# A change to a kernel

A Trainium2 kernel in raw Bass. Each change is traced through the code before it is run; then its result is given, and at the end why.

## The inputs

From the reference program:

~~~python
D_MODEL = 1024
BATCH = 1
SEQ = 256
DEPTH = 1
GRID_W = 64
D_MIX = D_MODEL
HEAD_DIM = 64
N_Q_HEADS = 8
N_KV_HEADS = 2
GQA_GROUP = N_Q_HEADS // N_KV_HEADS
ATTN_W = N_Q_HEADS * HEAD_DIM
KV_W = N_KV_HEADS * HEAD_DIM
LRU_W = D_MIX - ATTN_W
LRU_BLOCKS = 8
LRU_BW = LRU_W // LRU_BLOCKS
LRU_C = 8.0
CONV_W = 4
CONV_PAD_L = 2
ROPE_THETA = 10000.0
ROPE_HALF = HEAD_DIM // 2
Q_BLOCK = 128
N_EXPERTS = 32
TOP_K = 4
D_FF = D_MODEL
SWIGLU_ALPHA = 1.702
SWIGLU_LIMIT = 7.0
MOE_BLOCK = 256
NORM_EPS = 1e-5
IN_W = ATTN_W + 2 * KV_W + 2 * LRU_W
DEPTH_2 = 2
MEM_LEN = 256
N_EVEN = (DEPTH_2 + 1) // 2
N_ODD = DEPTH_2 // 2
EPS = 1e-6
A_HEADS = 4
A_WIDTH = D_MODEL // 2
HEAD_DIM_2 = A_WIDTH // A_HEADS
IDX_HEADS = 16
IDX_DIM = 64
TOPK_MAX = 256
ROPE_THETA_2 = 500000.0
POOL_WINDOWS = (2, 4, 8, 16)
B_WIDTH = D_MODEL - A_WIDTH
POOL_GROUP = B_WIDTH // len(POOL_WINDOWS)
AB_SIZES = (A_WIDTH, A_WIDTH, A_WIDTH, B_WIDTH, IDX_HEADS * IDX_DIM, IDX_HEADS, IDX_DIM)
C_HEADS = 4
def setup_inputs(seed=0):
    out = dict(first_inputs(seed))
    for name, value in second_inputs(seed + 1).items():
        if name != "x":
            out[name + "_2"] = value
    return out
def setup_inputs(seed=0):
    import zlib
    import numpy as np
    out = dict(_drawn_inputs(seed))
    spreads = {}
    factors = {'b_gate': 7.039,
     'b_up': 8.0,
     'b_down': 6.932,
     'norm_cross_2': 8.0,
     'norm_mem_2': 5.876,
     'a_q_norm_2': 8.0,
     'a_k_norm_2': 8.0,
     'conv_b_in_2': 5.544,
     'conv_dw_b_2': 3.117,
     'conv_ln_b_2': 6.406,
     'cross_q_norm_2': 8.0,
     'cross_k_norm_2': 8.0}
    for name, (base, spread) in spreads.items():
        noise = np.random.default_rng([zlib.crc32(name.encode()), seed]).standard_normal(out[name].shape)
        drawn = base * np.exp(spread * noise) if base else spread * noise
        out[name] = __import__('jax').numpy.asarray(drawn.astype(out[name].dtype))
    for name, factor in factors.items():
        out[name] = (out[name] * factor).astype(out[name].dtype)
    return out
~~~

## The kernel

This version passes the check below. Parts that the changes do not touch are left out, as marked.

~~~python
from contextlib import ExitStack
import numpy as np
import concourse.bass as bass
from concourse import mybir
F32 = mybir.dt.float32
I32 = mybir.dt.int32
ALU = mybir.AluOpType
ACT = mybir.ActivationFunctionType
AX = mybir.AxisListType.X
P = 128
T = 256
D = 1024
C = D // P
UNIT = 2048
RING = 12
E = 32
NARROW = 64
# ... lines 18 to 20 left out
NG = FF2 // 256
# ... lines 22 to 24 left out
IDX = 64
INDEX_BANKS = (0, 1, 6, 7)
ROUNDS = 64 // 8
FAR = -3.0e38
TAKEN = -3.4e38
# ... lines 30 to 38 stand in the diff
    AT[_name] = N_UNITS
    N_UNITS += _n
HELD = 8
EARLY = AT["w_out"]
assert EARLY % HELD == 0 and RING == 12
# ... lines 44 to 47 left out
def slot_of(u):
    return u % HELD if u < EARLY else (u - EARLY) % RING
def loads_of(u):
    if u < EARLY:
        return u // HELD + 1
    return (u - EARLY) // RING + 1 + (EARLY // HELD if slot_of(u) < HELD else 0)
# ... lines 54 to 75 left out
RES = {1: 0, 3: 1, 4: 2, 5: 3, 6: 4, 7: 5}
STATS = (0, 2, 3, 5, 7, 9, 11, 13)
DEVS = (0, 2, 4, 8, 10, 12, 14, 16)
SCALED = {0: 0, 2: 1, 3: 2, 4: 3, 5: 4, 6: 5, 7: 6}
UNSCALED = {2: 0, 3: 2, 4: 3, 5: 4, 6: 5, 7: 6}
def stat_bank(n):
# ... lines 82 to 89 stand in the diff
    def mark(self, ins):
        ins.then_inc(self.sem, 1)
        self.n += 1
    def settle(self):
        self.eng.wait_ge(self.sem, self.offset + self.n)
    def link(self, ins):
        self.mark(ins)
        self.settle()
def build(nc, x, mem, stream, vecs, tables, moe_b, b_down, w_router, b_router, mem_kv, out):
    with ExitStack() as ctx:
        def sb(name, shape, dt=F32):
            return ctx.enter_context(nc.sbuf_tensor(name, shape, dt))
        def sem(name):
            return ctx.enter_context(nc.semaphore(name))
        ring = sb("ring", [P, RING, UNIT])
        xT = sb("xT", [P, C, T])
        xn = sb("xn", [P, C, T])
        xg = sb("xg", [P, C, T])
        sq = sb("sq", [P, C, T])
# ... lines 109 to 114 left out
        tsq = sb("tsq", [P, 2, 512])
        tv = sb("tv", [P, 2, 512])
        prob = sb("prob", [P, 2, 2, T])
        pT = sb("pT", [P, 2, 2, T])
        std = sb("std", [P, 512])
        rinv = sb("rinv", [P, 512])
# ... lines 121 to 128 left out
        un = sb("un", [P, 2, T])
# ... lines 130 to 135 left out
        PS = [ctx.enter_context(nc.psum_tensor(f"bank{i}", [P, 512], F32)) for i in range(8)]
# ... lines 137 to 140 left out
        def reg(a, *shape, rows=P):
            n = int(np.prod(shape))
            v = B[0:rows, a:a + n]
            if len(shape) == 2:
                return v.rearrange("p (a b) -> p a b", a=shape[0])
            if len(shape) == 3:
                return v.rearrange("p (a b c) -> p a b c", a=shape[0], b=shape[1])
            return v
        def two(bank):
            return PS[bank][:, :].rearrange("p (a t) -> p a t", a=2)
        def over(ap, n):
            return ap.unsqueeze(1).broadcast_to((P, n, ap.shape[-1]))
# ... lines 153 to 165 left out
        def spare(t, a, *shape):
            v = t[:, :, :].rearrange("p a b -> p (a b)")[:, a:a + int(np.prod(shape))]
            return v.rearrange("p (a b) -> p a b", a=shape[0]) if len(shape) == 2 else v
# ... lines 169 to 177 left out
        G = reg(7680, 2, E + 1)
# ... lines 179 to 186 left out
        GT = reg(8192, T)
# ... lines 188 to 198 left out
        dv = reg(4640, 2, 512)
        up = reg(5664, 4, 272)
# ... lines 201 to 213 left out
        co = [reg(10240, 8, T), reg(2048, 8, T)]
        rmem = reg(12304, T)
        def held(i, a):
            return ring[:, HELD + i, :].rearrange("p (a b) -> p a b", a=a)
        memT = held(0, 8)
# ... lines 219 to 226 stand in the diff
        csg = reg(6400, 2, T)
        ON_PE = (7,)
# ... lines 229 to 236 left out
        kept = {8: (reg(0, UNIT),), 9: (reg(UNIT, UNIT),), 7: (reg(2 * UNIT, UNIT),),
                10: (flat4(prob), flat4(pT)), 11: (flat(tsq), flat(tv))}
        kept_count = 16 * sum(len(parts) for parts in kept.values())
        GATE_BANKS = (4, 5, 6, 7, 0, 1, 4, 5)
        hstd = [std[:, :], prob[:, 0, :, :].rearrange("p b t -> p (b t)"), prob[:, 1, 0, :]]
# ... lines 242 to 256 stand in the diff
            f_sig f_h conv_sig hp_ready diag_ready dwc_mm cross_ready hc_pe hc_dve lnsum_mm lnd_ready lnsq_ready
            lnstd_ready lnz_ready lnsig_ready yc_ready out_stored""".split()
        S = {n: sem(n) for n in names}
        moe_sem_names = """sel_ready selg_ready selT_mm selT_ready xa_mm xgt_ready xs_mm xs_ready y_mm y_ready
            y_zero y_half wscat_mm chain chain2
            g_mm g_ready u_mm u_ready tg_mm tu_mm sig_in sig_ready h_ready""".split()
# ... lines 263 to 265 left out
        block = ctx.enter_context(nc.Block())
        @block.sync
        def _(sp):
# ... lines 269 to 272 left out
            sp.dma_start(xT[:], x).then_inc(S["x_loaded"], 16)
            for u in range(HELD):
                if u == 2:
                    sp.dma_start(ring[:, HELD, :], mem).then_inc(S["mem_loaded"], 16)
# ... lines 277 to 401 left out
        def _(pe):
            def tile(u, t, n=P):
                return ring[:, slot_of(u), t * P:t * P + n]
            def await_unit(u):
                pe.wait_ge(landed[slot_of(u)], 16 * loads_of(u))
            def stationary(u, dst, rhs, ready=None, after=None):
                await_unit(u)
                for m in range(2):
                    for k in range(C):
                        if ready is not None and m == 0:
                            pe.wait_ge(ready[0], ready[1] + k // ready[2] + 1)
                        mm = pe.matmul(dst[:, m, :], tile(u, m * C + k), rhs[:, k, :], start=(k == 0),
                                       stop=(k == C - 1))
                        if after is not None and (m, k) in after:
                            after[m, k]()
                mm.then_inc(S["units_done"], 1)
            def gained(n):
                return S["xg_ready"], C * n, 1
            def normed(n):
                return S["xn_ready"], 4 * SCALED[n], 2
            def stat(n):
                pe.wait_ge(S["ssum_ready"], n + 1)
                for b in range(2):
                    for c in range(2):
                        mm = pe.matmul(PS[stat_bank(n)][:, b:b + 1], sq[:, c, b * P:(b + 1) * P], tb("ones")[:, 0:1],
                                       start=(c == 0), stop=(c == 1))
                if n == 2:
                    pe.wait_ge(S["unsum_ready"], 1)
                    for b in range(2):
                        mm = pe.matmul(PS[stat_bank(n)][:, 2 + b:3 + b], un[:, 0, b * P:(b + 1) * P],
                                       tb("ones")[:, 0:1], start=True, stop=True)
                mm.then_inc(S["stat_mm"], 1)
            def spread(n):
                pe.wait_ge(S["std_ready"], DEVS[n] + (4 if n == 2 else 2))
                for bank, src in ((4, nst), (7, nst2)) if n == 2 else ((stat_bank(n), nst),):
                    for b in range(2):
                        mm = pe.matmul(PS[bank][:, b * P:(b + 1) * P], src[:, b:b + 1].broadcast_to((P, P)),
                                       tb("ident"), start=True, stop=True)
                mm.then_inc(S["stat_mm"], 1)
            def first_unit(n, u, dst):
                stationary(u, dst, xg, gained(n), {(0, 7): lambda: stat(n), (1, 4): lambda: spread(n)})
# ... lines 443 to 668 left out
            def tokens_major(g):
# ... lines 670 to 675 left out
                mm.then_inc(S["tok_mm"], 1)
# ... lines 677 to 692 left out
            def gates_major():
                pe.wait_ge(S["lg_ready"], 3)
                for tk in range(2):
# ... lines 696 to 702 stand in the diff
                gates_major()
# ... lines 704 to 710 stand in the diff
                    mm = pe.matmul(bank[:, tk * P:(tk + 1) * P], selg[:, tk, :], tb("ident"), start=True,
                                   stop=True)
# ... lines 713 to 715 left out
            def pick_tokens(n, w):
                pe.wait_ge(M["sel_ready"], n + 1)
                for tk in range(2):
                    for h in range(2):
                        at = 512 * (h ^ w)
# ... lines 721 to 729 left out
            def scatter_halves(n, part):
                if part == 0:
                    pe.wait_ge(M["y_zero"], n + 1)
                for c in ((0, 4, 1, 5), (2, 6, 3, 7))[part]:
                    rows = slice(NARROW * (c // 4), NARROW * (c // 4 + 1))
# ... lines 735 to 739 left out
            def weights(e, j, kk, h):
                if isinstance(e, int) and j in kept:
                    at = D * kk + 512 * h
                    part = UNIT // len(kept[j])
# ... lines 744 to 840 left out
                def down(j, kk, h):
                    f = 2 * (j - 8) + kk
                    mm = pe.matmul(PS[6 + h][:, :], hT[f // 4][:, f % 4, :], weights(e, j, kk, h),
                                   start=(f == 0), stop=(f == C - 1))
                    if frees and kk == h == 0:
                        mm.then_inc(S["units_done"], 1)
                    return mm
# ... lines 848 to 954 left out
            for j in range(4):
# ... lines 956 to 967 left out
                else:
                    for i in range(4):
                        at = 4 * (j - 2) + i
# ... lines 971 to 988 left out
            await_unit(u)
            pe.wait_ge(S["pooled_ready"], 4)
# ... lines 991 to 993 left out
            def score2(a, bank):
                pe.wait_ge(S["dqn_ready"], 4)
# ... lines 996 to 1000 left out
            def output2(a, bank):
                h = a - 8
                for kb in range(2):
# ... lines 1004 to 1014 stand in the diff
            heads(8, 4, score2, output2, pooled_part)
            for j in range(4):
                part_linear(AT["ab_out"] + j, j, mix, (0, 1, 2, 3), False, (S["o_ready"], 9) if j == 0 else None)
            def cross(l):
                cq, c_o = AT[f"cq{l}"], AT[f"co{l}"]
# ... lines 1020 to 1051 left out
                score(first, two(2)).then_inc(S["score_mm"], 1)
                head_sum(4 * l + 2, PS[5])
                score(first + 1, two(3)).then_inc(S["score_mm"], 1)
# ... lines 1055 to 1060 left out
            def head_sum(p, bank):
                pe.wait_ge(S["cqsum_ready"], p + 1)
                for b in range(2):
                    at = T + 2 * (p % 4) + b
                    mm = pe.matmul(bank[:, at:at + 1], tsq[:, p % 2, b * P:(b + 1) * P],
                                   tb("ones")[:, 0:1], start=True, stop=True)
# ... lines 1067 to 1099 stand in the diff
                if j >= 4:
                    pe.wait_ge(S["hp_ready"], j - 3)
                if j == 0:
                    first_unit(5, AT["conv_in"], two(0))
# ... lines 1104 to 1108 left out
            for t in range(TAPS):
                pe.wait_ge(S["diag_ready"], t + 1)
                for h in range(2):
                    mm = pe.matmul(PS[4 + t % 2][halves[(h + t) % 2], 0:T], diag[halves[h], t % NDIAG, :],
                                   hp[halves[h], c, t:t + T], start=(t < 2), stop=(t == TAPS - 2),
                                   skip_group_check=True)
# ... lines 1115 to 1151 left out
                key_scales(1, 0, 4)
                key_scales(1, 1, 7)
# ... lines 1154 to 1160 stand in the diff
                wide_pass(e, e, True)
                pe.br(f"pe_kept{e}_done")
# ... lines 1163 to 1172 left out
        def _(act):
            chain = Chain(act, S["act_chain"])
            def f(out_, in_, fn, **kw):
                return act.activation(out_, in_, fn, **kw)
            def squares(n, j):
                if n == 0:
                    act.wait_ge(S["x_loaded"], 32)
                elif n == 2:
                    act.wait_ge(S["xmoe_ready"], j + 1)
                else:
                    act.wait_ge(S["res_ready"], 4 * RES[n] + j + 1)
                f(sq[:, 2 * j:2 * j + 2, :], xT[:, 2 * j:2 * j + 2, :], ACT.Square).then_inc(S["sq_ready"], 1)
            def deviation(n, eps):
                if n == 0:
                    act.wait_ge(S["vec_loaded"], 32)
                act.wait_ge(S["stat_mm"], STATS[n] + 1)
                f(nst[:, :], PS[stat_bank(n)][:, 0:2], ACT.Sqrt, scale=1.0 / D, bias=V(eps)).then_inc(S["std_ready"], 1)
            def copy_spread(n):
                act.wait_ge(S["stat_mm"], STATS[n] + 2)
                f(rb[:, :], PS[7 if n == 2 else stat_bank(n)][:, 0:T], ACT.Copy).then_inc(S["rb_ready"], 1)
            def norm(n, eps="eps6"):
                for j in range(4):
                    squares(n, j)
                deviation(n, eps)
                copy_spread(n)
# ... lines 1198 to 1326 left out
            for a in range(8):
# ... lines 1328 to 1335 left out
                if a % 2:
                    act.wait_ge(S["o_mm"], a + 1)
                    f(at1[:, a // 2, :], two(4)[:, 0, :], ACT.Copy).then_inc(S["o_ready"], 2)
            act.wait_ge(S["o_ready"], 8)
            f(sq[:, 0:4, :], at1[:, :, :], ACT.Square).then_inc(S["osq_ready"], 1)
# ... lines 1341 to 1346 left out
            for tk in range(2):
                last = f(exr[:, tk, :], lg[:, tk, 0:E], ACT.Exp, bias=gs[:, tk:tk + 1])
            last.then_inc(S["gex_ready"], 1)
            act.wait_ge(S["std_ready"], DEVS[1] + 2)
            for g in range(4):
                act.wait_ge(S["tok_mm"], g + 1)
                f(xtok[:, g // 2, 512 * (g % 2):512 * (g % 2) + 512], PS[6 + g % 2][:, :], ACT.Identity,
                  scale=nst[:, g // 2:g // 2 + 1])\
# ... lines 1355 to 1362 stand in the diff
                f(xgt, PS[4][:, :], ACT.Copy).then_inc(M["xgt_ready"], 1)
            def copy_xs(n):
                act.wait_ge(M["xs_mm"], nth(n, 0))
                f(xs[:, :, :], PS[5][:, :].rearrange("p (c n) -> p c n", c=4), ACT.Copy).then_inc(M["xs_ready"], 1)
            def widen_xs(n):
# ... lines 1368 to 1373 left out
                f(xw[:, 0:4, NARROW:WIDE], pb[:, :, NARROW:WIDE], ACT.Copy).then_inc(M["xs_ready"], 1)
            def selected(n, bank):
                act.wait_ge(M["selT_mm"], n + 1)
                f(selgT, bank[:, 0:T], ACT.Copy).then_inc(M["selT_ready"], 1)
            def halves(n):
                for kind in range(2):
                    name, dst = (("g", gA), ("u", uA))[kind]
                    act.wait_ge(M[f"{name}_mm"], nth(n, 0))
                    f(dst[0], PS[4 + kind][:, :], ACT.Copy).then_inc(M[f"{name}_ready"], 1)
# ... lines 1383 to 1463 left out
            for j in range(4):
                act.wait_ge(S["units_done"], AT["dk"] + j + 1)
                if j >= 2:
                    act.wait_ge(S["dstat_mm"], j - 1)
                f(tsq[:, j % 2, :], PS[2 + j % 2][:, :], ACT.Square).then_inc(S["dsq_ready"], 1)
                f(dqk[:, 2 * j:2 * j + 2, :], two(2 + j % 2), ACT.Identity, scale=V("ak" if j < 2 else "aq"))\
                    .then_inc(S["dqk_ready"], 1)
                for h in range(4 * j, 4 * j + 4):
                    relu(h)
                if j < 2:
                    act.wait_ge(S["dstat_mm"], j + 1)
                    if j:
                        act.wait_ge(S["dqn_ready"], 1)
                    f(std[:, :], PS[4][:, :], ACT.Sqrt, scale=1.0 / P, bias=V("eps6")).then_inc(S["dstd_ready"], 1)
            act.wait_ge(S["dstat_mm"], 4)
# ... lines 1479 to 1493 stand in the diff
                first = 12 + 4 * l
                def query(j):
                    p = 4 * l + j
                    if j == 0:
                        await_first(cross_norm(l))
# ... lines 1499 to 1505 left out
                    for c in range(2):
                        last = f(cqn[l][:, 2 * j + c, :], src[:, c, :], ACT.Identity,
                                 scale=V(f"cqg{l}", c))
                    last.then_inc(S["cq_raw"], 1)
# ... lines 1510 to 1520 left out
                f(rq[:, 0:6], PS[5][:, T:T + 6], ACT.Sqrt, scale=1.0 / T, bias=V("eps6")).then_inc(S["cqstd_ready"], 1)
                heads(first, 4, rq, lambda a: two(2 + a % 2),
# ... lines 1523 to 1535 stand in the diff
            ffn(0)
            norm(5)
            for h in range(2):
                chain.mark(f(fold[64 * h:64 * (h + 1), :], tb("ident")[64 * h:64 * (h + 1), 64 * h:64 * (h + 1)], ACT.Copy))
            def tap(t):
                f(diag[:, t % NDIAG, :], fold, ACT.Copy, scale=V("dw", ON_PE[0] * TAPS + t))\
                    .then_inc(S["diag_ready"], 1)
            for j in range(8):
                if j == 2:
                    chain.settle()
# ... lines 1546 to 1586 left out
        def _(dve):
# ... lines 1588 to 1590 left out
            def gains(n, j, gain):
                if n == 0:
                    dve.wait_ge(S["x_loaded"], 32)
                elif n == 2:
                    dve.wait_ge(S["xmoe_ready"], j + 1)
                else:
                    dve.wait_ge(S["res_ready"], 4 * RES[n] + j + 1)
                for c in (2 * j, 2 * j + 1):
                    g = gfm[:, c:c + 1] if n == 2 else V(gain, c)
                    ts(xg[:, c, :], xT[:, c, :], g, None, ALU.mult).then_inc(S["xg_ready"], 1)
            def add_squares(n, j):
                dve.wait_ge(S["sq_ready"], 4 * n + j + 1)
                settle()
                if j:
                    o = tt(sq[:, 0:2, :], sq[:, 0:2, :], sq[:, 2 * j:2 * j + 2, :], ALU.add)
                    if j < 3:
                        mark(o)
                    else:
                        o.then_inc(S["ssum_ready"], 1)
# ... lines 1610 to 1622 left out
            def normalize(n):
                dve.wait_ge(S["xg_ready"], C * n + C)
                dve.wait_ge(S["rb_ready"], SCALED[n] + 1)
                for j in range(4):
                    tt(xn[:, 2 * j:2 * j + 2, :], xg[:, 2 * j:2 * j + 2, :], over(rb[:, :], 2), ALU.mult)\
                        .then_inc(S["xn_ready"], 1)
            def scale_first(u, bank, dst, done):
                dve.wait_ge(S["units_done"], u + 1)
                tt(dst, two(bank), over(rb[:, :], 2), ALU.mult).then_inc(done, 1)
# ... lines 1632 to 1639 stand in the diff
                    gains(n, j, gain)
                    add_squares(n, j)
            def heads(first, count, scale, between=None, sparse=False, paired=False):
                def maxima(a):
                    dve.wait_ge(S["score_mm"], a + 1)
# ... lines 1645 to 1649 left out
                    if sparse:
                        src = tv[:, a % 2, :].rearrange("p (b t) -> p b t", b=2)
                        for b in range(2):
                            at = 2 * (a % 4) + b
# ... lines 1654 to 1658 left out
                    if scale is rq:
                        at = 2 * (a % 4)
# ... lines 1661 to 1873 left out
                def spread(v):
                    return v.unsqueeze(3).broadcast_to((P, 4, 1, WIDE) if wide else (P, 4, 2, NARROW))
                gb, ub = (PS[4 + w], PS[5 - w]) if wide else (PS[6], PS[7])
                g_, u_, s_ = ge[w], ue[w], (sg, gA[0])[w]
                def gate():
                    dve.wait_ge(M["tg_mm"], nth(n, w))
                    step.link(tt(cast(g_), cast(gb[:, :]), spread(bias[0]), ALU.add))
                    ts(g_, g_, 7.0, None, ALU.min).then_inc(M["sig_in"], 1)
# ... lines 1882 to 1988 left out
            def add_index(h):
                dve.wait_ge(S["relu_ready"], h + 1)
                for b in range(2):
# ... lines 1992 to 1994 left out
                    else:
                        if b == 0:
                            dve.wait_ge(S["relu_used"], h)
                        last = stt(to, src, iw[:, b, h:h + 1], to, ALU.mult, ALU.add)
                last.then_inc(S["relu_used"], 1)
            def turn_pair(j):
                pair = dqk[:, 2 * j:2 * j + 2, :]
# ... lines 2002 to 2011 left out
                last = tt(pair[low], straight, drot[j][low], ALU.add)
                if j < 2:
                    link(last)
                    last = tt(pair, pair, rinv[:, :].rearrange("p (a t) -> p a t", a=2), ALU.mult)
                last.then_inc(S["dqn_ready"], 1)
            for j in range(4):
                for h in range(4 * j, 4 * j + 4):
                    add_index(h)
                if j:
                    dve.wait_ge(S["dqn_ready"], j)
# ... lines 2022 to 2030 left out
            for rnd in range(ROUNDS):
                for b in range(2):
                    mark(dve.max(m8b[:, b, :], sc[:, b, 0:(b + 1) * P]))
                settle()
                for b in range(2):
# ... lines 2036 to 2042 stand in the diff
            link(tt(w2[:, 3:4, 15:272], w1[:, 3:4, 15:272], w1[:, 3:4, 7:264], ALU.add))
            rc = tb("rcount").rearrange("p (g t) -> p g t", g=4)
            for g in range(4):
                w = w2 if g % 2 else w1
                mark(tt(iqt[:, 0, 16 * g:16 * g + 16], w[:, g, 16:32], rc[:, g, :], ALU.mult))
                link(stt(iqt[:, 1, :], w[:, g, 16:272], 0.5 ** (g + 1), up[:, g, 16:272], ALU.mult, ALU.subtract))
                mark(dve.tensor_copy(w1[:, g, 16:256], iqt[:, 1, 16:256]))
                tt(w1[:, g, 0:16], iqt[:, 0, 16 * g:16 * g + 16], up[:, g, 16:32], ALU.subtract)\
                    .then_inc(S["pooled_ready"], 1)
                dve.wait_ge(S["pooled_ready"], g + 1)
            turn_pair(3)
            dve.wait_ge(S["dstd_ready"], 3)
# ... lines 2055 to 2061 left out
            def cross(l):
# ... lines 2063 to 2075 left out
                        query_scales(6, 8, 2)
                for j in range(3):
# ... lines 2078 to 2103 stand in the diff
            dve.wait_ge(S["pads_ready"], 9)
            def gated(j):
                dve.wait_ge(S["conv_sig"], j + 1)
                stt(hp[:, j, 30:30 + T], two(j % 4)[:, 0, :] if j else un[:, 0, :], V("cin_b", j), csg[:, j % 2, :], ALU.add, ALU.mult)\
# ... lines 2108 to 2111 left out
            last = {}
            for group in ((0, 1), (2, 3), (4, 5, 6)):
                for t in range(TAPS):
                    for c in group:
# ... lines 2116 to 2119 left out
                        else:
                            dve.wait_ge(S["dve_chain"], last[c])
# ... lines 2122 to 2136 left out
            for j in range(4):
                pair = hc[:, 2 * j:2 * j + 2, :]
# ... lines 2139 to 2156 left out
def stationary_units(w):
    n = w.shape[1] // 256
    return w.reshape(C, P, n, 2, P).transpose(2, 1, 3, 0, 4).reshape(n, P, UNIT)
def row_units(w):
    kk = UNIT // w.shape[1]
    n = w.shape[0] // (P * kk)
    return w.reshape(n, kk, P, w.shape[1]).transpose(0, 2, 1, 3).reshape(n, P, UNIT)
def lay_out_stream(a):
# ... lines 2165 to 2173 left out
    for kind, name in enumerate(("lru_wa", "lru_wi")):
# ... lines 2175 to 2200 left out
    put("conv_in", stationary_units(a["conv_w_in_2"][0].reshape(D, 2, C, P).transpose(0, 2, 1, 3)
                                    .reshape(D, 2 * D)))
    put("conv_out", stationary_units(a["conv_w_out_2"][0]))
    for l in range(2):
        put(f"ck{l}", stationary_units(a["cross_wk_2"][l]))
# ... lines 2206 to 2218 stand in the diff
    def put(name, m):
        v[:, VAT[name]:VAT[name] + m.shape[1]] = m
    for name, value in (("norm1", a["norm1_g"][0]), ("norm2", a["norm2_g"][0]), ("final", a["final_g"]),
                        ("mix0", a["norm_mix_2"][0]), ("mix1", a["norm_mix_2"][1]),
# ... lines 2223 to 2287 left out
    gate, up = (a[n][0].reshape(E, 2, 4, P) for n in ("b_gate", "b_up"))
# ... lines 2289 to 2308 left out
~~~

## The check

Each version is built for the chip and then run in the instruction-level simulator with its race detector on. The run must end, and the outputs must be finite and agree with the reference within bounds. A version can fail by a data race, a semaphore race, a deadlock, NaN or inf, wrong values, a read of memory that it has not written, or a refusal by the build. The simulator fills memory that was never written with NaN and refuses most reads of bytes that still belong to an earlier tile.

## Change 1, to the kernel above

~~~diff
--- before.py
+++ after.py
@@ -30,9 +30,9 @@
 PLAN = [("lru_x", 2), ("q", 2), ("lru_w", 1), ("lru_gate", 2), ("kv", 1), ("cv0", 4), ("ck0", 4),
         ("w_out", 4), ("moe", 12 * E),
         ("iqa", 2), ("ikiw", 1), ("iqb", 2), ("dk", 2), ("dq", 2), ("u", 2), ("dv", 2), ("pool", 1), ("ab_out", 4),
-        ("cq0", 4), ("co0", 4), ("ffn0", 3 * NG),
+        ("cq0", 4), ("co0", 4), ("ffn0", 3 * NG + 1),
         ("conv_in", 8), ("ck1", 4), ("cv1", 4), ("conv_out", 4),
-        ("cq1", 4), ("co1", 4), ("ffn1", 3 * NG)]
+        ("cq1", 4), ("co1", 4), ("ffn1", 3 * NG + 1)]
 AT = {}
 N_UNITS = 0
 for _name, _n in PLAN:
@@ -82,8 +82,11 @@
     return 4 if n == 1 else 6
 def cross_norm(l):
     return 3 + 3 * l
-def ffn_gate_unit(g):
-    return 3 * g - 1 if g else 0
+JOBS = 2 * NG - 2
+LINKED = JOBS + 12
+PARTS = (4, 4, 3)
+def halves_of(v):
+    return PARTS[v % 3]
 class Chain:
     def __init__(self, eng, sem, offset=0):
         self.eng, self.sem, self.offset, self.n = eng, sem, offset, 0
@@ -219,8 +222,24 @@
         kst = [held(1, 8), ckn[1]]
         vst = [held(2, 2), cvt[1]]
         memn = held(3, 8)
-        fh = [reg(512 * s, 2, T) for s in range(2)]
-        fs = [reg(1024 + 512 * s, 2, T) for s in range(2)]
+        fh = reg(0, 2 * NG, T)
+        fs = [reg(7680 + 512 * s, 2, T) for s in range(2)]
+        tx = [reg(5632 + 512 * i, 4, P) for i in range(4)]
+        job_sets = [reg(8704, 3, 512), reg(10240, 3, 512), spare(xg, 0, 3, 512), spare(sq, 0, 3, 512)]
+        down_sets = [reg(a, 3, 512) for a in (8704, 10240, 5632, 7168)]
+        copied = [reg(11776 + 256 * s, 2, P) for s in range(2)]
+        outer = [reg(12288 + P * s, P) for s in range(2)]
+        down_part = reg(11776, 5, P)
+        def quarter(t, kn):
+            return t[:, 0:kn * P].rearrange("p (k t) -> p k t", k=kn)
+        th_ = [[quarter(t, kn) for t in ts_] for kn, ts_ in zip(PARTS, (
+            (tsq[:, 0, :], tsq[:, 1, :], tv[:, 0, :]),
+            (tv[:, 1, :], prob[:, 0, :, :].rearrange("p b t -> p (b t)"), prob[:, 1, :, :].rearrange("p b t -> p (b t)")),
+            (pT[:, 0, :, :].rearrange("p b t -> p (b t)"), pT[:, 1, :, :].rearrange("p b t -> p (b t)"), rinv)))]
+        def hidden(p):
+            return fh[:, 8 * p:8 * p + 2 * PARTS[p], :]
+        def weight_set(i):
+            return job_sets[i % 4] if i < JOBS else down_sets[(i - JOBS) % 4]
         hp = reg(0, 8, 286)
         hc = reg(2304, 8, T)
         yc = reg(4352, 8, T)
@@ -242,15 +261,15 @@
         landed = [sem(f"landed{s}") for s in range(RING)]
         names = """x_loaded vec_loaded consts_loaded router_loaded mem_loaded bd_loaded pads_ready units_done
             sq_ready unsum_ready stat_mm std_ready xn_ready res_ready dve_chain act_chain
-            xg_ready ssum_ready rb_ready un_ready down_mm
+            xg_ready ssum_ready rb_ready un_ready wsum_ready tsum_ready quad_mm quad_copied comb_ready
             lam_exp lx_ready xc_ready qraw_ready qsq_ready vk_ready lgate_ready hstat_mm hstd_ready rot_mm
             qn_ready lru_mm lru_ev lgsq_ready m_ready mult_ready lru_ready
             score_mm nmax_ready exp_done probs_ready pT_mm pT_ready o_mm o_ready
             osq_ready ostat_mm ostd_ready mixed_ready cv_mm
             rout_mm lg_ready gex_ready mask_ready cnt_mm flag_ready tok_mm tok_ready
-            gt_mm gt_ready moe_mm xmoe_ready kept_loaded
+            moe_mm xmoe_ready kept_loaded
             iq_ready irot_in iqn_ready iw_ready iscore_mm relu_ready relu_used
-            dqk_ready dsq_ready dstat_mm dstd_ready drot_in dqn_ready dv_ready u_ready pooled_ready pool_mix
+            dqk_ready dsq_ready dstat_mm dstd_ready drot_in dqn_ready uv_ready pooled_ready
             msq_ready mstat_mm mstd_ready memn_ready ck_raw cksq_ready kstd_ready krec_ready kb_mm kn_ready
             cv_ready k_spilled v_spilled kv_back mem_back ksum_mm cq_raw cqsq_ready cqstat_mm cqstd_ready
             cksum_ready cqsum_ready
@@ -696,7 +715,7 @@
                     for r in range(P // E):
                         mm = pe.matmul(PS[7][E * r:E * (r + 1), tk * P:(tk + 1) * P], G[:, tk, 0:E], tb("ident"),
                                        start=True, stop=True)
-                mm.then_inc(S["gt_mm"], 1)
+                mm.then_inc(S["tok_mm"], 1)
             def first_tokens():
                 pe.wait_ge(S["tok_ready"], 4)
                 pick_tokens(0, 0)
@@ -704,7 +723,7 @@
                 preload((4, 5))
                 turn_tokens(0, 0)
                 preload((6, 7))
-                pe.wait_ge(S["gt_ready"], 1)
+                pe.wait_ge(S["tok_ready"], 5)
             def select_T(n, frees, bank):
                 pe.wait_ge(M["selg_ready"], n + 1)
                 for tk in range(2):
@@ -1004,11 +1023,11 @@
                     mm = pe.matmul(bank[:, 0, :], dv[:, kb, h * P:(h + 1) * P], pT[:, a % 2, kb, :],
                                    start=(kb == 0), stop=(kb == 1))
                 return mm
-            pe.wait_ge(S["dv_ready"], 2)
+            pe.wait_ge(S["uv_ready"], 4)
             def pooled_part(a):
                 j = a - 8
                 if j == 0:
-                    pe.wait_ge(S["pool_mix"], 4)
+                    pe.wait_ge(S["uv_ready"], 8)
                 elif j >= 2:
                     pe.wait_ge(S["nmax_ready"], a + 1)
                 part_linear(AT["ab_out"] + j, j, mix, (4, 5, 6, 7), True, None)
@@ -1067,33 +1086,76 @@
                 mm.then_inc(S["cqstat_mm"], 1)
             def ffn(l):
                 first, n = AT[f"ffn{l}"], cross_norm(l) + 1
-                at = [first]
-                for g in range(NG):
-                    for kind in range(2):
-                        bank = 4 + 2 * (g % 2) + kind
-                        if g >= 2:
-                            pe.wait_ge(S["f_h"], NG * l + g - 1)
-                        if g == kind == 0:
-                            first_unit(n, at[0], two(bank))
-                        else:
-                            stationary(at[0], two(bank), xn, normed(n) if g == 0 else None)
-                        at[0] += 1
-                    if g:
-                        down(l, g - 1, at)
-                down(l, NG - 1, at)
-            def down(l, g, at):
-                u = at[0]
-                at[0] += 1
-                await_unit(u)
-                pe.wait_ge(S["f_h"], NG * l + g + 1)
-                for m in range(C):
-                    for kk in range(2):
-                        mm = pe.matmul(PS[m // 2][:, (m % 2) * T:(m % 2 + 1) * T], tile(u, kk * C + m),
-                                       fh[g % 2][:, kk, :], start=(g == 0 and kk == 0 and m % 2 == 0),
-                                       stop=(g == NG - 1 and kk == 1), skip_group_check=True)
-                    if g == NG - 1 and m % 2 and m < C - 1:
-                        mm.then_inc(S["down_mm"], 1)
-                mm.then_inc(S["units_done"], 1)
+                def products(i, u, kn, x, sums, regions, names, opens=False, closes=False):
+                    ws = weight_set(i)
+                    old = {(k, t): x[:, kn * k:kn * (k + 1), P * t:P * (t + 1)] for k in range(2) for t in range(2)}
+                    weights_ = {"A11": 0, "A12": kn, "D": C, "A22": C + kn}
+                    use = {1: ("A11", old[0, 0]), 2: ("A12", old[1, 0]), 3: (2, old[1, 1]), 4: ("A22", sums[3]),
+                           5: (0, sums[0]), 6: (1, sums[1]), 7: ("D", sums[2])}
+                    for p in names:
+                        a, b = use[p]
+                        for k in range(kn):
+                            lhs = ws[:, a, k * P:(k + 1) * P] if isinstance(a, int) else tile(u, weights_[a] + k)
+                            mm = pe.matmul(regions[p], lhs, b[:, k, :], start=opens and p == names[0] and k == 0,
+                                           stop=closes and p == names[-1] and k == kn - 1, skip_group_check=True)
+                    return mm
+                def piece(bank, r):
+                    return PS[bank][:, r * P:(r + 1) * P]
+                stationary(first, two(4), xg, gained(n), {(0, 7): lambda: stat(n), (1, 4): lambda: spread(n)})
+                stationary(first + 1, two(5), xn, normed(n))
+                def job_bank(i):
+                    return 4 + (i + 2) % 4
+                def job_regions(i):
+                    return {p: piece(job_bank(i), r) for p, r in ((1, 0), (2, 0), (5, 1), (3, 1), (7, 2), (4, 2), (6, 3))}
+                def job_first(i):
+                    if i >= 2:
+                        pe.wait_ge(S["f_h"], NG * l + i // 2)
+                    else:
+                        pe.wait_ge(S["tsum_ready"], 4 * l + 1)
+                    pe.wait_ge(S["wsum_ready"], LINKED * l + i + 1)
+                    products(i, first + 2 + i, 4, xn, tx, job_regions(i), (1, 5, 7, 6), opens=True)\
+                        .then_inc(S["quad_mm"], 1)
+                def job_rest(i):
+                    pe.wait_ge(S["comb_ready"], JOBS * l + i + 1)
+                    products(i, first + 2 + i, 4, xn, tx, job_regions(i), (2, 3, 4), closes=True)\
+                        .then_inc(S["units_done"], 1)
+                def down_regions(j):
+                    x, y = 2 * j, 2 * j + 1
+                    at = {p: piece(x, r) for p, r in ((5, 0), (1, 1), (7, 2), (6, 3))}
+                    at.update({p: piece(y, r) for p, r in ((2, 0), (3, 1), (4, 2))})
+                    return at
+                def down(v, names):
+                    j, p = v // 3, v % 3
+                    b = th_[p]
+                    kn = PARTS[p]
+                    turned = hidden(p)[:, 0:kn, P:T]
+                    return products(JOBS + v, first + 2 * NG + v, kn, hidden(p), (turned, b[0], b[1], b[2]),
+                                    down_regions(j), names, opens=p == 0, closes=p == 2)
+                def down_first(v):
+                    if v < 3:
+                        pe.wait_ge(S["tsum_ready"], 4 * l + 2 + v)
+                    pe.wait_ge(S["wsum_ready"], LINKED * l + JOBS + v + 1)
+                    mm = down(v, (5, 1, 7, 6))
+                    if v % 3 == 2:
+                        mm.then_inc(S["quad_mm"], 1)
+                def down_rest(v):
+                    down(v, (2, 3, 4)).then_inc(S["units_done"], 1)
+                job_first(0)
+                for i in range(1, JOBS):
+                    job_first(i)
+                    job_rest(i - 1)
+                down_first(0)
+                down_first(1)
+                job_rest(JOBS - 1)
+                down_rest(0)
+                down_rest(1)
+                for v in range(2, 9):
+                    down_first(v)
+                    down_rest(v)
+                for v in range(9, 12):
+                    down_first(v)
+                for v in range(9, 12):
+                    down_rest(v)
             cross(0)
             ffn(0)
             for j in range(8):
@@ -1154,7 +1216,7 @@
             output_linear(AT["conv_out"], yc, (S["yc_ready"], 0, 1), spread_keys_again)
             cross(1)
             ffn(1)
-            assert AT["ffn1"] + 3 * NG == N_UNITS
+            assert AT["ffn1"] + 3 * NG + 1 == N_UNITS
             pe.br("pe_done")
             for e, here in kept_from:
                 pe.bass.switch_bb(f"pe_wide{e}", parent=here)
@@ -1355,8 +1417,8 @@
                     .then_inc(S["tok_ready"], 1)
             def first_tokens():
                 copy_picked(0, 0)
-                act.wait_ge(S["gt_mm"], 1)
-                f(GT[:, :], PS[7][:, 0:T], ACT.Copy).then_inc(S["gt_ready"], 1)
+                act.wait_ge(S["tok_mm"], 5)
+                f(GT[:, :], PS[7][:, 0:T], ACT.Copy).then_inc(S["tok_ready"], 1)
                 copy_xs(0)
             def copy_picked(n, w):
                 act.wait_ge(M["xa_mm"], nth(n, w))
@@ -1479,15 +1541,15 @@
             f(rq[:, :], PS[5][:, 0:8], ACT.Sqrt, scale=1.0 / P, bias=V("eps6")).then_inc(S["dstd_ready"], 1)
             for j in range(2):
                 act.wait_ge(S["units_done"], AT["u"] + j + 1)
-                f(up[:, 2 * j:2 * j + 2, 16:272], two(2 + j), ACT.Copy).then_inc(S["u_ready"], 1)
+                f(up[:, 2 * j:2 * j + 2, 16:272], two(2 + j), ACT.Copy).then_inc(S["uv_ready"], 1)
             act.wait_ge(S["units_done"], AT["dv"] + 2)
             for b in range(2):
-                f(dv[:, b, :], PS[6 + b][:, :], ACT.Copy).then_inc(S["dv_ready"], 1)
+                f(dv[:, b, :], PS[6 + b][:, :], ACT.Copy).then_inc(S["uv_ready"], 1)
             act.wait_ge(S["relu_used"], 16)
             act.wait_ge(S["units_done"], AT["pool"] + 1)
             for g in range(4):
                 f(mix[:, 4 + g, :], two(g // 2)[:, g % 2, :], ACT.Identity, scale=V("pool_scale", g))\
-                    .then_inc(S["pool_mix"], 1)
+                    .then_inc(S["uv_ready"], 1)
             heads(8, 4, 1.0, lambda a: tv[:, a % 2, :].rearrange("p (b t) -> p b t", b=2),
                   lambda a, bank: f(mix[:, a - 8, :], bank[:, 0, :], ACT.Copy))
             def cross(l):
@@ -1523,13 +1585,30 @@
                       lambda a, bank: f(co[l][:, 2 * (a - first):2 * (a - first) + 2, :], bank, ACT.Copy),
                       last_query, None, last_deviation)
             def ffn(l):
-                for g in range(NG):
+                def sigmoid(g):
                     if g == 0:
                         await_first(cross_norm(l) + 1)
                     else:
-                        act.wait_ge(S["units_done"], AT[f"ffn{l}"] + ffn_gate_unit(g) + 1)
+                        act.wait_ge(S["units_done"], AT[f"ffn{l}"] + 2 * g + 1)
                     f(fs[g % 2][:, :, :], two(4 + 2 * (g % 2)) if g else un[:, :, :], ACT.Sigmoid)\
                         .then_inc(S["f_sig"], 1)
+                def copy_products(i):
+                    act.wait_ge(S["quad_mm"], (JOBS + 4) * l + i + 1)
+                    if i < JOBS:
+                        dst, bank = copied[i % 2], 4 + (i + 2) % 4
+                    else:
+                        dst, bank = down_part[:, 0:2, :], 2 * (i - JOBS)
+                        if i > JOBS:
+                            act.wait_ge(S["res_ready"], 4 * RES[cross_norm(l) + 1] + 4 + i - JOBS)
+                    f(dst, PS[bank][:, 0:2 * P].rearrange("p (a t) -> p a t", a=2), ACT.Copy)\
+                        .then_inc(S["quad_copied"], 1)
+                sigmoid(0)
+                for i in range(JOBS):
+                    copy_products(i)
+                    if i % 2:
+                        sigmoid((i + 1) // 2)
+                for j in range(4):
+                    copy_products(JOBS + j)
             norm(3)
             cross(0)
             norm(4)
@@ -1632,8 +1711,62 @@
             def norm(n, gain, u, bank):
                 rescale(n)
                 scale_first(u, bank, un[:, :, :], S["un_ready"])
-            def residual(first, n, gain):
+            def weight_sums(l, i):
+                kn = 4 if i < JOBS else halves_of(i - JOBS)
+                u = AT[f"ffn{l}"] + (2 + i if i < JOBS else 2 * NG + i - JOBS)
+                slot = slot_of(u)
+                dve.wait_ge(landed[slot], 16 * loads_of(u))
+                if JOBS <= i < JOBS + 4:
+                    dve.wait_ge(S["units_done"], AT[f"ffn{l}"] + 2 + (JOBS, JOBS, JOBS, JOBS)[i - JOBS] - (2, 1, 0, 0)[i - JOBS])
+                elif i >= 4:
+                    dve.wait_ge(S["units_done"], u - 3)
+                elif i:
+                    dve.wait_ge(S["units_done"], AT[f"ffn{l}"] + 1)
+                def block(t):
+                    return ring[:, slot, t * P:(t + kn) * P]
+                a11, a12, a21, a22 = block(0), block(kn), block(C), block(C + kn)
+                s1, s2, s4 = (weight_set(i)[:, r, 0:kn * P] for r in range(3))
+                mark(tt(s1, a21, a22, ALU.add))
+                link(tt(a21, a21, a11, ALU.subtract))
+                link(tt(s2, s1, a11, ALU.subtract))
+                tt(s4, a12, s2, ALU.subtract).then_inc(S["wsum_ready"], 1)
+            def token_sums(x, kn, t1, t2, t3, t4):
+                b11, b12 = x[:, 0:kn, 0:P], x[:, 0:kn, P:T]
+                b21, b22 = x[:, kn:2 * kn, 0:P], x[:, kn:2 * kn, P:T]
+                mark(tt(t3, b12, b22, ALU.subtract))
+                link(tt(t1, b12, b11, ALU.subtract))
+                link(tt(t2, b22, t1, ALU.subtract))
+                tt(t4, b21, t2, ALU.subtract).then_inc(S["tsum_ready"], 1)
+            def combine(l, i):
+                bank = PS[4 + (i + 2) % 4]
+                dve.wait_ge(S["quad_copied"], (JOBS + 4) * l + i + 1)
+                p1, p5, u_ = copied[i % 2][:, 0, :], copied[i % 2][:, 1, :], outer[i % 2]
+                link(tt(u_, bank[:, 3 * P:4 * P], p1, ALU.add))
+                mid = bank[:, P:3 * P].rearrange("p (a t) -> p a t", a=2)
+                link(tt(mid, mid, over(u_, 2), ALU.add))
+                tt(bank[:, 3 * P:4 * P], bank[:, 2 * P:3 * P], p5, ALU.add).then_inc(S["comb_ready"], 1)
+            def combine_down(l, j):
+                bank = PS[2 * j]
+                dve.wait_ge(S["quad_copied"], (JOBS + 4) * l + JOBS + j + 1)
+                p5, p1, mid, last = down_part[:, 0, :], down_part[:, 1, :], down_part[:, 2:4, :], down_part[:, 4, :]
+                link(tt(last, bank[:, 3 * P:4 * P], p1, ALU.add))
+                pair = bank[:, :].rearrange("p (a r t) -> p a r t", a=2, r=2)[:, :, 0, :]
+                link(tt(mid, pair, over(last, 2), ALU.add))
+                link(tt(last, down_part[:, 3, :], p5, ALU.add))
+                whole = xT[:, 2 * j:2 * j + 2, :].rearrange("p a t -> p (a t)")
+                mark(tt(whole, whole, down_part[:, 1:5, :].rearrange("p a t -> p (a t)"), ALU.add))
+            def finish_down(l, j):
+                dve.wait_ge(S["units_done"], AT[f"ffn{l}"] + 2 * NG + 3 * j + 3)
+                settle()
+                part = xT[:, 2 * j:2 * j + 2, :].rearrange("p a t -> p (a t)")[:, 0:3 * P]
+                tt(part, PS[2 * j + 1][:, 0:3 * P], part, ALU.add).then_inc(S["res_ready"], 1)
+                if l == 0:
+                    gains(5, j, "mix1")
+                    add_squares(5, j)
+            def residual(first, n, gain, between=None):
                 for j in range(4):
+                    if between and j == 2:
+                        between()
                     dve.wait_ge(S["units_done"], first + j + 1)
                     tt(xT[:, 2 * j:2 * j + 2, :], two(j), xT[:, 2 * j:2 * j + 2, :], ALU.add)\
                         .then_inc(S["res_ready"], 1)
@@ -2036,7 +2169,7 @@
                     seen = sc[:, b, 0:(b + 1) * P]
                     mark(dve.match_replace(seen, m8b[:, b, :], seen, TAKEN))
                 settle()
-            dve.wait_ge(S["u_ready"], 2)
+            dve.wait_ge(S["uv_ready"], 2)
             link(tt(w1[:, :, 1:272], up[:, :, 1:272], up[:, :, 0:271], ALU.add))
             link(tt(w2[:, 1:4, 3:272], w1[:, 1:4, 3:272], w1[:, 1:4, 1:270], ALU.add))
             link(tt(w1[:, 2:4, 7:272], w2[:, 2:4, 7:272], w2[:, 2:4, 3:268], ALU.add))
@@ -2078,26 +2211,50 @@
                     add_query(j)
                 query_scales(0, 6, 1)
                 heads(first, 4, rq, last_scale)
-                residual(AT[f"co{l}"], cross_norm(l) + 1, f"ffn{l}")
+                def first_weights():
+                    dve.wait_ge(S["score_mm"], first + 4)
+                    weight_sums(l, 0)
+                residual(AT[f"co{l}"], cross_norm(l) + 1, f"ffn{l}", first_weights)
                 norm(cross_norm(l) + 1, f"ffn{l}", AT[f"ffn{l}"], 4)
             def ffn(l):
-                for g in range(NG):
-                    n = NG * l + g
-                    dve.wait_ge(S["f_sig"], n + 1)
-                    gb, ub = two(4 + 2 * (g % 2)) if g else un[:, :, :], two(5 + 2 * (g % 2))
+                def gate(g):
+                    dve.wait_ge(S["f_sig"], NG * l + g + 1)
+                    gb = two(4 + 2 * (g % 2)) if g else un[:, :, :]
                     link(tt(fs[g % 2][:, :, :], gb, fs[g % 2][:, :, :], ALU.mult))
-                    dve.wait_ge(S["units_done"], AT[f"ffn{l}"] + ffn_gate_unit(g) + 2)
-                    tt(fh[g % 2][:, :, :], ub, fs[g % 2][:, :, :], ALU.mult).then_inc(S["f_h"], 1)
+                def up(g):
+                    dve.wait_ge(S["units_done"], AT[f"ffn{l}"] + 2 * g + 2)
+                    tt(fh[:, 2 * g:2 * g + 2, :], two(5 + 2 * (g % 2)), fs[g % 2][:, :, :], ALU.mult)\
+                        .then_inc(S["f_h"], 1)
+                def hidden_sums(p):
+                    kn = PARTS[p]
+                    dve.wait_ge(S["f_h"], NG * l + (4, 8, NG)[p])
+                    token_sums(hidden(p), kn, hidden(p)[:, 0:kn, P:T], *th_[p])
+                token_sums(xn, 4, *tx)
+                weight_sums(l, 1)
+                gate(0)
+                up(0)
+                for i in range(JOBS):
+                    combine(l, i)
+                    weight_sums(l, i + 2)
+                    if i % 2:
+                        gate((i + 1) // 2)
+                    elif i:
+                        up(i // 2)
+                        if i in (8, 16):
+                            hidden_sums(i // 8 - 1)
+                up(NG - 1)
+                hidden_sums(2)
+                weight_sums(l, JOBS + 2)
+                weight_sums(l, JOBS + 3)
                 for j in range(4):
+                    combine_down(l, j)
                     if j < 3:
-                        dve.wait_ge(S["down_mm"], 3 * l + j + 1)
-                    else:
-                        dve.wait_ge(S["units_done"], AT[f"ffn{l}"] + 3 * NG)
-                    tt(xT[:, 2 * j:2 * j + 2, :], two(j), xT[:, 2 * j:2 * j + 2, :], ALU.add)\
-                        .then_inc(S["res_ready"], 1)
-                    if l == 0:
-                        gains(5, j, "mix1")
-                        add_squares(5, j)
+                        weight_sums(l, JOBS + 3 * j + 4)
+                    finish_down(l, j)
+                    if j < 3:
+                        weight_sums(l, JOBS + 3 * j + 5)
+                    if j < 2:
+                        weight_sums(l, JOBS + 3 * j + 6)
             cross(0)
             ffn(0)
             norm(5, "mix1", AT["conv_in"], 0)
@@ -2206,13 +2363,14 @@
         put(f"cv{l}", row_units(a["cross_wv_2"][l]))
         put(f"cq{l}", stationary_units(a["cross_wq_2"][l]))
         put(f"co{l}", stationary_units(a["cross_wo_2"][l]))
-        f = s[AT[f"ffn{l}"]:AT[f"ffn{l}"] + 3 * NG]
+        f = s[AT[f"ffn{l}"]:AT[f"ffn{l}"] + 3 * NG + 1]
         g, u = (stationary_units(a[n][l]) for n in ("ffn_w_gate_2", "ffn_w_up_2"))
-        d = row_units(a["ffn_w_down_2"][l])
-        for i in range(NG):
-            f[ffn_gate_unit(i)] = g[i]
-            f[ffn_gate_unit(i) + 1] = u[i]
-            f[min(3 * i + 4, 3 * NG - 1)] = d[i]
+        f[0:2 * NG:2], f[1:2 * NG:2] = g, u
+        for p in range(3):
+            rows = np.zeros((D, D), np.float32)
+            part = a["ffn_w_down_2"][l][D * p:D * (p + 1)]
+            rows[:len(part)] = part
+            f[2 * NG + p::3] = stationary_units(rows)
     return s
 def lay_out_vectors(a):
     v = np.zeros((P, NV), np.float32)
~~~

### Trace

1. Hunks in order.
 - PLAN: each ffn grows to 3*NG+1 units. JOBS, LINKED and PARTS are new.
 - Regions: fh, fs, tx, job_sets, down_sets, copied, outer, down_part and th_ are laid over B, xg, sq, tsq, tv, prob, pT and rinv.
 - Semaphores: wsum, tsum, quad_mm, quad_copied and comb are new. gt_* folds into tok_*, and u/dv/pool_mix into uv_ready.
 - PE: gates count on tok_mm, dv waits on uv_ready 4 and the pool mix on uv_ready 8, and ffn becomes seven-product jobs in banks 4-7 plus down in banks 0-7.
 - ACT: renamed increments, `sigmoid`, `copy_products`.
 - DVE: `weight_sums`, `token_sums`, `combine`, `combine_down`, `finish_down`, a residual hook and a new ffn loop.
 - Host: ffn stream order, with down as three row parts.

2. Sizes. PARTS sums to 11 row blocks of 256, so NG = 11, JOBS = 20 and LINKED = 32. fh is B 0..5632, tx 5632..7680, fs 7680..8704, job_sets[0..1] 8704..11776, copied 11776..12288, outer 12288..12544, down_part 11776..12416. Units are 2 + 20 + 12 = 34 = 3*11+1, so the PLAN count and the assert agree.

3. Is the algebra right? s1 = A21+A22, D = A21-A11, s2 = s1-A11, s4 = A12-s2; t1 = B12-B11, t2 = B22-t1, t3 = B12-B22, t4 = B21-t2. D·t3 carries two sign flips and A22·t4 enters with plus. `combine` gives u = P6+P1, r1 = P5+u, r2 = P7+u, r3 = r2+p5; PE then adds P2, P3 and P4 to r0, r1 and r2. All four quarters are right. For kn = 3, A12 starts at tile 3 and A22 at C+3, matching 768 rows zero-padded. Down uses `turned` as t1 and never reads the overwritten B12.

4. PSUM accumulation. start=True falls only on the first product of a bank. The Trainium skill's PSUM page says that it clears the bank's bits, that clear bits overwrite, and that VectorE writes leave bits alone. r1..r3 are therefore overwritten at first and added to after `combine`, because PE set their bits. Down opens bank 2j on product 5 and bank 2j+1 on product 2. Every DVE operand pair has at most one PSUM input. This closes.

5. Do job banks collide with readers? job_bank: 0→6, 1→7, 2→4, 3→5, 19→5. Job 2 waits f_h ≥ 1, so gate 0 and up 0 have left banks 4 and 5. Job 18 waits f_h ≥ 9, reached by up(8) in trip 16. ACT copies bank r0..r1 after quad_mm, DVE follows quad_copied, and PE follows comb_ready. `copied[i%2]`: job_first(i) follows job_rest(i-2), which waited for combine(i-2). Banks 4-7 in down come after tsum 4l+4, hence after up(10). Ordered.

6. Can the loop deadlock? Trip 18: weight_sums(20) wants units_done first+20, meaning job 17; job_rest(17) needs job_first(18) (wsum 19, done in trip 16) and comb 18. Trip 19: weight_sums(21) wants first+21, job 18, which follows job_first(19) with wsum 20. up(10) wants first+22; PE reaches job_rest(19) past down_first(0) and (1), whose wsum 21 and 22 and tsum 2 and 3 are present. The tail issues v = 2, 3, then 4, 5, 6, then 7, 8, 9, then 10, 11. Each v ≥ 4 waits for u-3, the unit four earlier. combine_down(3) needs v = 11, issued in j = 2. No cycle appears.

7. Are weight sets overwritten early? Set 1 covers B 10240..11776, which is co[0]; weight_sums(1) waits first+1, behind all co0 matmuls. xg and sq as sets wait on the same first unit, which contains stat and spread. Jobs reuse after u-4. down_sets[2] and [3] wait first+22, after the last job reads tx. Set 0, written earlier, waits for four scores; who else holds 8704..10240 is in left-out lines.

8. Renamed counts. ACT issues u, dv and pool copies in order, giving uv_ready 2, 4 and 8; the waits match. `gates_major()` runs after tok_ready 4, so tok_mm 5 is the gates. ACT's `down_part` write for j waits res_ready 4*RES+4+j, reached by finish_down(j-1). These close.

9. Does every new DVE read wait for its writer? Inside `weight_sums`, `token_sums`, `combine` and `combine_down` dependent steps carry `link`. `hidden_sums` has an explicit f_h wait on DVE's own writes. finish_down settles before rereading xT. One read remains: `token_sums(xn, 4, *tx)`, the first line of ffn. Its first instruction is `mark(tt(t3, b12, b22, ALU.subtract))` with x = xn, with no wait before it.

10. Who writes xn? `normalize`, on DVE: four tt into xn, `.then_inc(S["xn_ready"], 1)` each, not counted by the chain. `norm` is `rescale(n)` then `scale_first(...)`. Its only wait is units_done first+1. Could that cover xn? Unit `first` reads xg (`stationary(first, two(4), xg, ...)`) and depends on stat and spread, never on xn_ready; only unit first+1 waits `normed(n)`. The wait is met without the xn writes having completed. un, by contrast, is covered for gate(0) through f_sig.

11. Is issue order enough? The Trainium skill's VectorE page states that the drain does not make a same-engine read after write safe, though an intervening op removed the staleness in measurement. An un write does sit between, but that orders nothing by semaphore. The neighbouring code waits in like places: `dve.wait_ge(S["xg_ready"], C * n + C)` before normalize reads DVE's own xg. The body of `rescale` is left out, so a wait at its end cannot be excluded. Printed lines show none.

12. A second place: rmem is B 12304..12560, and `outer` writes 12288..12544 in ffn0. Whether rmem is reused for ck1 and cv1 after mem_back is in left-out lines. If it is, values go wrong; the printed lines do not decide it.

13. Forecast. Algebra, banks, counts and progress hold. The riskiest access is the first read of xn in `token_sums`, which no printed wait orders after normalize's writes; it occurs in ffn0 on every schedule and would be reported as a race before any output is compared. The rmem overlap ranks behind it as possible. A hidden wait in `rescale` would turn the forecast towards a pass.

Verdict before the run: it fails with a data race (chance of passing: 42 in 100).

### Result

The version failed with a data race.

~~~text
RaceCondition: Single-core race (core 0)
READ(xn) without proper synchronization with prior op WRITE(xn) which is DVE instruction #859, but this READ is only synchronized with DVE instructions through #858.
Prior Instruction I-10460 : DVE TensorTensor wait:S[rb_ready]>=4 out=[dt.float32@xn_set:[[2048, 128], [1, 512]]] in=[dt.float32@xg_set:[[2048, 128], [1, 512]], dt.float32@rb_set:[[256, 128], [0, 2], [1, 256]]] op=AluOpType.mult  update:S[xn_ready]++1
Current Instruction I-10466 : DVE TensorTensor out=[dt.float32@B_set+6656:[[12560, 128], [1, 512]]] in=[dt.float32@xn_set+128:[[2048, 128], [256, 4], [1, 128]], dt.float32@xn_set+1152:[[2048, 128], [256, 4], [1, 128]]] op=AluOpType.subtract  update:S[dve_chain]++1
~~~

## Why change 1 failed

Another version passed the same check. Against the failing version:

~~~diff
--- before.py
+++ after.py
@@ -1609,11 +1609,14 @@
                         sigmoid((i + 1) // 2)
                 for j in range(4):
                     copy_products(JOBS + j)
+                    if l == 0:
+                        squares(5, j)
             norm(3)
             cross(0)
             norm(4)
             ffn(0)
-            norm(5)
+            deviation(5, "eps6")
+            copy_spread(5)
             for h in range(2):
                 chain.mark(f(fold[64 * h:64 * (h + 1), :], tb("ident")[64 * h:64 * (h + 1), 64 * h:64 * (h + 1)], ACT.Copy))
             def tap(t):
@@ -1717,7 +1720,7 @@
                 slot = slot_of(u)
                 dve.wait_ge(landed[slot], 16 * loads_of(u))
                 if JOBS <= i < JOBS + 4:
-                    dve.wait_ge(S["units_done"], AT[f"ffn{l}"] + 2 + (JOBS, JOBS, JOBS, JOBS)[i - JOBS] - (2, 1, 0, 0)[i - JOBS])
+                    dve.wait_ge(S["units_done"], AT[f"ffn{l}"] + 2 + JOBS - (3, 2, 0, 0)[i - JOBS])
                 elif i >= 4:
                     dve.wait_ge(S["units_done"], u - 3)
                 elif i:
@@ -2229,6 +2232,7 @@
                     kn = PARTS[p]
                     dve.wait_ge(S["f_h"], NG * l + (4, 8, NG)[p])
                     token_sums(hidden(p), kn, hidden(p)[:, 0:kn, P:T], *th_[p])
+                dve.wait_ge(S["xn_ready"], 4 * SCALED[cross_norm(l) + 1] + 4)
                 token_sums(xn, 4, *tx)
                 weight_sums(l, 1)
                 gate(0)
~~~

`normalize(4)`, which runs before the first `ffn`, writes xn in four DVE instructions. The first is I-10460, whose `wait:S[rb_ready]>=4` equals `SCALED[4] + 1`. Each increments only `xn_ready`, which DVE does not wait on in the printed lines. `scale_first` then waits for `units_done`, a unit that reads xg, not xn. `token_sums(xn, 4, *tx)` follows at once: I-10466 subtracts two xn slices into B at 6656, which is `tx[2]` (5632 + 1024). The message says that this read is synchronized only through DVE #858, while the write is #859.

The deciding rule comes from the message: DVE program order does not order a read after a write. The Trainium skill agrees that the drain gives no such safety. In the printed lines of the passing kernel before the change only PE reads xn, behind `normed`.

The repair's `dve.wait_ge(S["xn_ready"], 4 * SCALED[cross_norm(l) + 1] + 4)` waits for 16, or 28 when l is 1, so all four writes have landed: a cure.

On a chip harm is unlikely: the skill measured that one intervening DVE op removes the staleness, and `scale_first`'s op stands between even the last xn write and the read. Not run.

The trace in hindsight. The forecast was right, and for the real cause: steps 9 to 11 named the pair.

Step 6, "No cycle appears", is false. In the failing version DVE's `finish_down(0, 0)` runs `add_squares(5, 0)`, which waits `sq_ready` 21. ACT gives that only in `norm(5)`, after all of `ffn(0)`. ACT meanwhile stops at `copy_products(JOBS + 1)`, which waits `quad_mm` 22 from PE's `down_first(5)`; that waits `wsum_ready` 26 from `weight_sums(0, JOBS + 5)`, which DVE issues only after `finish_down(0, 0)`.

Step 8's counts are right, and the passing version keeps those waits. Step 4 is loose on r3: `job_rest` adds only to r0, r1 and r2 after `combine`. This deadlock lies behind the race and was not run; the passing version issues `squares(5, j)` inside `ffn`.

The message shows that the left-out `rescale` hid no sufficient wait. Step 12's rmem overlap remains in the passing version and did not fail there.

To carry over. When a change makes an engine read a buffer that it wrote for another engine, check that a wait of the reader itself (for example on the writes' semaphore, or on one raised behind a wait on it, as `f_sig` is for un) or an explicit drain covers those writes; and when it adds a wait between two engines' loops, run both loops through the later trips.
